# Rescheduling pass over the trunk: conditioning-section timing, layer-0 start-up order, first FFN columns, and the odd mixer's output update and merges

A Trainium2 kernel in Tile, reviewed for correctness before it was run.

## The reference

~~~python
import math
import jax
import jax.numpy as jnp
from jax import lax
import numpy as np
D_MODEL = 1024
BATCH = 1
SEQ = 1024
DEPTH = 2
N_EVEN = (DEPTH + 1) // 2
N_ODD = DEPTH // 2
RMS_EPS = 1e-6
GDN_HEADS = 4
GDN_DK = 128
GDN_DV = 128
GDN_QK_W = GDN_HEADS * GDN_DK
GDN_V_W = GDN_HEADS * GDN_DV
GDN_CONV = 4
GDN_CHUNK = 64
POOL_WINDOWS = (2, 4, 8, 16)
POOL_GROUPS = len(POOL_WINDOWS)
POOL_GROUP_W = 128
POOL_W = POOL_GROUPS * POOL_GROUP_W
EVEN_QKV = 2 * GDN_QK_W + GDN_V_W
EVEN_IN = EVEN_QKV + GDN_V_W + 2 * GDN_HEADS + POOL_W
EVEN_OUT = GDN_V_W + POOL_W
DIL_PATTERNS = ((128, 1), (512, 4), (2048, 16))
ATT_GROUPS = len(DIL_PATTERNS)
ATT_HEADS = 8
ATT_DH = 128
ATT_W = ATT_HEADS * ATT_DH
ODD_IN = ATT_GROUPS * 3 * ATT_W
ATT_BLOCK = 128
D_FF = 2816
FFN_CONV = 3
kernel_name = "hybrid_gdn_pool_dilated_alibi_convffn"
def rms_norm(x, gain):
    xf = x.astype(jnp.float32)
    y = xf * lax.rsqrt(jnp.mean(xf * xf, axis=-1, keepdims=True) + RMS_EPS)
    return (y * gain.astype(jnp.float32)).astype(x.dtype)
def l2_norm(x):
    xf = x.astype(jnp.float32)
    return xf * lax.rsqrt(jnp.sum(xf * xf, axis=-1, keepdims=True) + RMS_EPS)
def causal_dwconv(x, w):
    K, C = w.shape
    return lax.conv_general_dilated(
        x, w[:, None, :].astype(x.dtype), window_strides=(1,), padding=[(K - 1, 0)],
        dimension_numbers=("NWC", "WIO", "NWC"), feature_group_count=C)
def gated_delta_rule(q, k, v, g, beta):
    B, T, H, dk = q.shape
    dv = v.shape[-1]
    C = GDN_CHUNK
    N = T // C
    f32 = jnp.float32
    def chunks(t):
        return t.astype(f32).reshape(B, N, C, H, -1).transpose(0, 3, 1, 2, 4)
    q = chunks(q) * (dk ** -0.5)
    k = chunks(k)
    v = chunks(v)
    g = g.astype(f32).reshape(B, N, C, H).transpose(0, 3, 1, 2)
    beta = beta.astype(f32).reshape(B, N, C, H).transpose(0, 3, 1, 2)
    gc = jnp.cumsum(g, axis=-1)
    idx = jnp.arange(C)
    causal = idx[:, None] >= idx[None, :]
    strict = idx[:, None] > idx[None, :]
    diff = gc[..., :, None] - gc[..., None, :]
    decay = jnp.where(causal, jnp.exp(jnp.where(causal, diff, 0.0)), 0.0)
    kb = k * beta[..., None]
    L = jnp.where(strict, jnp.einsum("bhncd,bhnsd->bhncs", kb, k) * decay, 0.0)
    rhs = jnp.concatenate([v * beta[..., None], kb * jnp.exp(gc)[..., None]], axis=-1)
    uw = lax.linalg.triangular_solve(L, rhs, left_side=True, lower=True,
                                     unit_diagonal=True)
    u, w = uw[..., :dv], uw[..., dv:]
    intra = jnp.where(causal, jnp.einsum("bhncd,bhnsd->bhncs", q, k) * decay, 0.0)
    qg = q * jnp.exp(gc)[..., None]
    kdec = k * jnp.exp(gc[..., -1:] - gc)[..., None]
    glast = jnp.exp(gc[..., -1])
    def step(S, xs):
        qg_i, kdec_i, u_i, w_i, intra_i, gl_i = xs
        v_new = u_i - jnp.einsum("bhck,bhkv->bhcv", w_i, S)
        o_i = (jnp.einsum("bhck,bhkv->bhcv", qg_i, S)
               + jnp.einsum("bhcs,bhsv->bhcv", intra_i, v_new))
        S = S * gl_i[..., None, None] + jnp.einsum("bhck,bhcv->bhkv", kdec_i, v_new)
        return S, o_i
    xs = tuple(jnp.moveaxis(t, 2, 0) for t in (qg, kdec, u, w, intra, glast))
    S0 = jnp.zeros((B, H, dk, dv), f32)
    _, o = lax.scan(step, S0, xs)
    return o.transpose(1, 0, 3, 2, 4).reshape(B, T, H, dv)
def multiscale_pool(p, pool_w, pool_scale):
    B, T, _ = p.shape
    pf = p.astype(jnp.float32).reshape(B, T, POOL_GROUPS, POOL_GROUP_W)
    csum = jnp.cumsum(pf, axis=1)
    t1 = jnp.arange(1, T + 1, dtype=jnp.float32)
    pooled = []
    for gi, win in enumerate(POOL_WINDOWS):
        cg = csum[:, :, gi]
        lag = jnp.pad(cg, ((0, 0), (win, 0), (0, 0)))[:, :T]
        cnt = jnp.minimum(t1, float(win))[None, :, None]
        pooled.append((cg - lag) / cnt)
    pooled = jnp.stack(pooled, axis=2) - pf
    y = jnp.einsum("btgc,gcd->btgd", pooled, pool_w.astype(jnp.float32))
    return (y.reshape(B, T, POOL_W) * pool_scale.astype(jnp.float32)).astype(p.dtype)
def even_mixer(h, w_in, w_out, conv_w, a_log, dt_bias, gdn_norm, pool_w, pool_scale):
    B, T, _ = h.shape
    proj = h @ w_in
    i1 = EVEN_QKV
    i2 = i1 + GDN_V_W
    i3 = i2 + GDN_HEADS
    i4 = i3 + GDN_HEADS
    qkv, z, b_raw, a_raw, pool_in = jnp.split(proj, [i1, i2, i3, i4], axis=-1)
    qkv = jax.nn.silu(causal_dwconv(qkv, conv_w))
    q, k, v = jnp.split(qkv, [GDN_QK_W, 2 * GDN_QK_W], axis=-1)
    q = l2_norm(q.reshape(B, T, GDN_HEADS, GDN_DK))
    k = l2_norm(k.reshape(B, T, GDN_HEADS, GDN_DK))
    v = v.reshape(B, T, GDN_HEADS, GDN_DV)
    beta = jax.nn.sigmoid(b_raw.astype(jnp.float32))
    g = -jnp.exp(a_log.astype(jnp.float32)) * jax.nn.softplus(
        a_raw.astype(jnp.float32) + dt_bias.astype(jnp.float32))
    o = gated_delta_rule(q, k, v, g, beta)
    o = rms_norm(o, gdn_norm) * jax.nn.silu(
        z.astype(jnp.float32).reshape(B, T, GDN_HEADS, GDN_DV))
    o_a = o.reshape(B, T, GDN_V_W).astype(h.dtype)
    o_b = multiscale_pool(pool_in, pool_w, pool_scale)
    return jnp.concatenate([o_a, o_b], axis=-1) @ w_out
def alibi_slopes(n_heads):
    return jnp.exp2(-8.0 * jnp.arange(1, n_heads + 1, dtype=jnp.float32) / n_heads)
def dilated_band_attention(q, k, v, dil, n_back, slopes):
    B, T, H, dh = q.shape
    L = T // dil
    nb = -(-L // ATT_BLOCK)
    Lp = nb * ATT_BLOCK
    def to_sub(t):
        t = t.reshape(B, L, dil, H, dh).transpose(0, 2, 3, 1, 4)
        t = jnp.pad(t, ((0, 0), (0, 0), (0, 0), (0, Lp - L), (0, 0)))
        return t.reshape(B, dil, H, nb, ATT_BLOCK, dh)
    def band(t):
        prev = jnp.pad(t, ((0, 0), (0, 0), (0, 0), (1, 0), (0, 0), (0, 0)))[:, :, :, :nb]
        return jnp.concatenate([prev, t], axis=4)
    qb = to_sub(q)
    kb = band(to_sub(k))
    vb = band(to_sub(v))
    a = jnp.arange(ATT_BLOCK)[:, None]
    j = jnp.arange(2 * ATT_BLOCK)[None, :]
    rel = ATT_BLOCK + a - j
    blk = jnp.arange(nb)[:, None, None]
    mask = (rel >= 0) & (rel <= n_back) & ((j >= ATT_BLOCK) | (blk > 0))
    bias = -(slopes * dil)[:, None, None, None] * rel.astype(jnp.float32)
    s = jnp.einsum("brhnqd,brhnkd->brhnqk", qb, kb) + bias
    s = jnp.where(mask, s, -jnp.inf)
    m = jnp.max(s, axis=-1, keepdims=True)
    p = jnp.exp(s - m)
    l = jnp.sum(p, axis=-1, keepdims=True)
    o = jnp.einsum("brhnqk,brhnkd->brhnqd", p, vb) / l
    lse = m + jnp.log(l)
    def from_sub(t):
        t = t.reshape(B, dil, H, Lp, -1)[:, :, :, :L]
        return t.transpose(0, 3, 1, 2, 4).reshape(B, T, H, -1)
    return from_sub(o), from_sub(lse)[..., 0]
def odd_mixer(h, w_in, w_out, q_norm, k_norm):
    B, T, _ = h.shape
    slopes = alibi_slopes(ATT_HEADS)
    outs, lses = [], []
    for gi, (window, dil) in enumerate(DIL_PATTERNS):
        cols = w_in[:, gi * 3 * ATT_W:(gi + 1) * 3 * ATT_W]
        proj = (h @ cols).astype(jnp.float32).reshape(B, T, 3, ATT_HEADS, ATT_DH)
        q = rms_norm(proj[:, :, 0], q_norm) * (ATT_DH ** -0.5)
        k = rms_norm(proj[:, :, 1], k_norm)
        v = proj[:, :, 2]
        o, lse = dilated_band_attention(q, k, v, dil, window // dil, slopes)
        outs.append(o)
        lses.append(lse)
    wts = jax.nn.softmax(jnp.stack(lses), axis=0)
    o = jnp.sum(wts[..., None] * jnp.stack(outs), axis=0)
    return o.reshape(B, T, ATT_W).astype(h.dtype) @ w_out
def conv_ffn(h, w_up, conv_w, conv_b, w_down):
    up = h @ w_up
    gate, val = jnp.split(up, 2, axis=-1)
    gate = causal_dwconv(gate, conv_w) + conv_b
    return (jax.nn.silu(gate) * val) @ w_down
def setup_inputs(seed: int = 0) -> dict:
    key = jax.random.key(seed)
    ks = jax.random.split(key, 24)
    f32 = jnp.float32
    D = D_MODEL
    def nrm(k, shape, s):
        return jax.random.normal(k, shape, f32) * s
    dt = jnp.exp(jax.random.uniform(ks[10], (N_EVEN, GDN_HEADS), f32,
                                    math.log(1e-3), math.log(1e-1)))
    return {
        "x": nrm(ks[0], (BATCH, SEQ, D), 1.0),
        "c": nrm(ks[1], (BATCH, D), 1.0),
        "ada_w": nrm(ks[2], (DEPTH, D, 6 * D), 0.5 * D ** -0.5),
        "ada_b": nrm(ks[3], (DEPTH, 6 * D), 0.01),
        "norm_mix": 1.0 + nrm(ks[4], (DEPTH, D), 0.02),
        "norm_ffn": 1.0 + nrm(ks[5], (DEPTH, D), 0.02),
        "ev_w_in": nrm(ks[6], (N_EVEN, D, EVEN_IN), D ** -0.5),
        "ev_w_out": nrm(ks[7], (N_EVEN, EVEN_OUT, D), EVEN_OUT ** -0.5),
        "gdn_conv_w": nrm(ks[8], (N_EVEN, GDN_CONV, EVEN_QKV), GDN_CONV ** -0.5),
        "gdn_a_log": jnp.log(jax.random.uniform(ks[9], (N_EVEN, GDN_HEADS), f32, 1.0, 16.0)),
        "gdn_dt_bias": dt + jnp.log(-jnp.expm1(-dt)),
        "gdn_norm": 1.0 + nrm(ks[11], (N_EVEN, GDN_DV), 0.02),
        "pool_w": nrm(ks[12], (N_EVEN, POOL_GROUPS, POOL_GROUP_W, POOL_GROUP_W), POOL_GROUP_W ** -0.5),
        "pool_scale": 1.0 + nrm(ks[13], (N_EVEN, POOL_W), 0.1),
        "od_w_in": nrm(ks[14], (N_ODD, D, ODD_IN), D ** -0.5),
        "od_w_out": nrm(ks[15], (N_ODD, ATT_W, D), ATT_W ** -0.5),
        "att_q_norm": 1.0 + nrm(ks[16], (N_ODD, ATT_DH), 0.02),
        "att_k_norm": 1.0 + nrm(ks[17], (N_ODD, ATT_DH), 0.02),
        "ffn_w_up": nrm(ks[18], (DEPTH, D, 2 * D_FF), D ** -0.5),
        "ffn_conv_w": nrm(ks[19], (DEPTH, FFN_CONV, D_FF), FFN_CONV ** -0.5),
        "ffn_conv_b": nrm(ks[20], (DEPTH, D_FF), 0.01),
        "ffn_w_down": nrm(ks[21], (DEPTH, D_FF, D), D_FF ** -0.5),
    }
def reference(x, c, ada_w, ada_b, norm_mix, norm_ffn, ev_w_in, ev_w_out, gdn_conv_w,
              gdn_a_log, gdn_dt_bias, gdn_norm, pool_w, pool_scale, od_w_in, od_w_out,
              att_q_norm, att_k_norm, ffn_w_up, ffn_conv_w, ffn_conv_b, ffn_w_down):
    cs = jax.nn.silu(c)
    for i in range(DEPTH):
        mod = (cs @ ada_w[i] + ada_b[i])[:, None, :]
        sh_m, sc_m, g_m, sh_f, sc_f, g_f = jnp.split(mod, 6, axis=-1)
        hm = rms_norm(x, norm_mix[i]) * (1.0 + sc_m) + sh_m
        if i % 2 == 0:
            e = i // 2
            y = even_mixer(hm, ev_w_in[e], ev_w_out[e], gdn_conv_w[e], gdn_a_log[e],
                           gdn_dt_bias[e], gdn_norm[e], pool_w[e], pool_scale[e])
        else:
            o = i // 2
            y = odd_mixer(hm, od_w_in[o], od_w_out[o], att_q_norm[o], att_k_norm[o])
        x = x + g_m * y
        hf = rms_norm(x, norm_ffn[i]) * (1.0 + sc_f) + sh_f
        x = x + g_f * conv_ffn(hf, ffn_w_up[i], ffn_conv_w[i], ffn_conv_b[i], ffn_w_down[i])
    return x
_drawn_inputs = setup_inputs
def setup_inputs(seed=0):
    import zlib
    import numpy as np
    out = dict(_drawn_inputs(seed))
    spreads = {}
    factors = {'ada_b': 3.697,
     'norm_mix': 8.0,
     'norm_ffn': 6.731,
     'gdn_a_log': 2.943,
     'gdn_norm': 8.0,
     'pool_scale': 2.89,
     'att_q_norm': 8.0,
     'att_k_norm': 8.0,
     'ffn_conv_b': 21.677}
    for name, (base, spread) in spreads.items():
        noise = np.random.default_rng([zlib.crc32(name.encode()), seed]).standard_normal(out[name].shape)
        drawn = base * np.exp(spread * noise) if base else spread * noise
        out[name] = jnp.asarray(drawn.astype(out[name].dtype))
    for name, factor in factors.items():
        out[name] = (out[name] * factor).astype(out[name].dtype)
    return out
~~~

## The kernel before

This version passed the check below.

Parts that the change does not touch are left out, as marked.

~~~python
from contextlib import ExitStack
import concourse.bass as bass
import concourse.tile as tile
from concourse import mybir
from concourse.bass import ds
from concourse.masks import make_identity
from concourse._compat import with_exitstack
F32 = mybir.dt.float32
F32R = mybir.dt.float32r
I32 = mybir.dt.int32
AF = mybir.ActivationFunctionType
ALU = mybir.AluOpType
PSUM = bass.MemoryType.PSUM
DRAM = bass.MemoryType.DRAM
P = 128
T = 1024
D = 1024
KT = D // P
TT = T // P
HALF = 512
EPS = 1e-6
NH = 4
HA = 8
DFF = 2816
NJ = DFF // P
DILS = (1, 4, 16)
WINDOWS = (2, 4, 8, 16)
NEG = -1e30
@with_exitstack
def trunk(ctx, tc, x, c, ada_w, ada_b, norm_mix, norm_ffn, ev_w_in, ev_w_out, gdn_conv_w,
# ... lines 31 to 33 left out
    pool = lambda name, bufs=1, **kw: ctx.enter_context(tc.tile_pool(name=name, bufs=bufs, **kw))
# ... lines 35 to 45 left out
    def tmp(tag, shape, bufs, dt=F32, pl=None):
        return (pl or pt).tile(list(shape), dt, tag=tag, name=nm(tag), bufs=bufs)
    def big(dt=F32, s="big"):
        return pb.tile([P, T], dt, tag="big", name=nm(s), bufs=24)
    def mm_ps():
        return psm.tile([P, T], F32, tag="mm", name=nm("mm"))
    def s_ps():
        return pss.tile([P, HALF], F32, tag="s", name=nm("sp"))
    def raw_tile():
        return pw.tile([P, HALF], F32, tag="raw", name=nm("raw"), bufs=4)
    def t2k():
        return tmp("t2k", [P, HALF], 8)
    def fill(pl, size):
        pl.tile([P, size // 4], F32, name=nm("fill"))
    HS = [slice(0, HALF), slice(HALF, T)]
    def blk4(t):
        return [t[:, u * P:(u + 1) * P] for u in range(4)]
    MM = 0.216
    def drain(gen):
        for _ in gen:
            pass
    def weave(chain, dense):
        for need in chain:
            if callable(need):
# ... lines 70 to 72 left out
            t = 0.0
            while t < need:
                c = next(dense, None)
                if c is None:
                    break
                t += c
    pa = [None]
    back = []
    by_pool = [False]
    beat, pace, secs_done, secs_due = [0], [3], [0], [12]
    def step_back(now=False):
        beat[0] += 1
        if (now or beat[0] % pace[0] == 0) and secs_done[0] < secs_due[0] and back and next(back[0], None) is None:
            back.pop(0)
    def sections(n):
        while secs_done[0] < n:
            if next(back[0], None) is None:
                back.pop(0)
    def rsqrt(y, xv, scale, a):
        nc.vector.tensor_scalar(out=xv, in0=xv, scalar1=scale, scalar2=EPS, op0=ALU.mult, op1=ALU.add)
        yi = y.bitcast(I32)
        nc.vector.tensor_scalar(out=yi, in0=xv.bitcast(I32), scalar1=1, scalar2=-1,
# ... lines 95 to 101 left out
    ident = cst.tile([P, P], F32, name="ident")
    make_identity(nc, ident)
    ones = cst.tile([P, P], F32, name="ones")
    nc.gpsimd.memset(ones, 1.0)
    GE = ALU.is_ge
    cols = cst.tile([P, 512], F32, name="cols")
# ... lines 108 to 140 left out
    def granule(src, shape=None):
        raw = raw_tile()
        last_w[0] = nc.sync.dma_start(raw if shape is None else raw.rearrange(shape[0], **shape[1]), src)
        hi = pw.tile([P, HALF], F32R, tag="whi", name=nm("whi"), bufs=9)
        lo = pw.tile([P, HALF], F32R, tag="wlo", name=nm("wlo"), bufs=9)
        split(hi, lo, raw, lo_eng[0])
        return hi, lo
    def units_c(w, cols_):
        blocks = [[] for _ in cols_]
        for g in range(0, KT, 4):
# ... lines 151 to 154 left out
        return blocks
    def unit_c(w, c0):
        return units_c(w, (c0,))[0]
    def mm3(ps, wb, mov, first, last):
        (wh, wl), (mh, ml) = wb, mov
        nc.tensor.matmul(ps, wh, mh, start=first, stop=False)
        nc.tensor.matmul(ps, wh, ml, start=False, stop=False)
        return nc.tensor.matmul(ps, wl, mh, start=False, stop=last)
    def units(pss_, blocks, h, halves=(0, 1), ks=range(KT), half_outer=False):
        order = [(k, hf) for hf in halves for k in ks] if half_outer else [(k, hf) for k in ks for hf in halves]
        for k, hf in order:
            for ps, wb in zip(pss_, blocks):
                p = ps[hf] if isinstance(ps, list) else ps[:, HS[hf]]
                last_mm[0] = mm3(p, wb[k], (h[k][0][:, HS[hf]], h[k][1][:, HS[hf]]), k == 0, k == KT - 1)
                step_back()
                yield 3 * MM
    def update(rows, hid, gate, xt, order, wide=False, done=None):
        wb = []
        for r in rows:
            g = [granule(r[:, q * HALF:(q + 1) * HALF]) for q in range(2)]
            wb.append([(a, b) for hi, lo in g for a, b in zip(blk4(hi), blk4(lo))])
        n = len(rows)
        ps = None
        for o, hf in order:
            s = HS[hf]
            if wide:
                ps = mm_ps() if hf == 0 else ps
                p = ps[:, s]
            else:
                p = s_ps()
            for i in range(n):
                mm3(p, wb[i][o], hid[i][hf], i == 0, i == n - 1)
                if i < n - 1:
                    yield 3 * MM
            if not wide:
                nc.vector.scalar_tensor_tensor(out=xt[o][:, s], in0=p, scalar=gate[:, o:o + 1], in1=xt[o][:, s],
                                               op0=ALU.mult, op1=ALU.add)
            elif hf:
                nc.vector.scalar_tensor_tensor(out=xt[o], in0=ps, scalar=gate[:, o:o + 1], in1=xt[o],
                                               op0=ALU.mult, op1=ALU.add)
            if done:
                done(o, hf)
            step_back()
            yield 3 * MM
    BY_TILE = [(o, hf) for o in range(KT) for hf in range(2)]
    BY_HALF = [[(o, hf) for o in range(KT)] for hf in range(2)]
    def row_blocks(w, ks):
        return [w[k * P:(k + 1) * P, :] for k in ks]
    cs = cst.tile([P, KT], F32, name="cs")
    mod = [cst.tile([P, 48], F32, name=f"mod{l}") for l in range(2)]
    def ada_steps(l, secs, raw_of):
# ... lines 206 to 209 left out
        for s in secs:
# ... lines 211 to 213 left out
            for k in range(KT):
                nxt = load(s, k + 1) if k < KT - 1 else None
                if by_pool[0]:
                    nc.scalar.activation(raw if k else acc, raw, AF.Copy, scale=cs[:, k:k + 1])
                    if k:
                        nc.gpsimd.tensor_tensor(out=acc, in0=acc, in1=raw, op=ALU.add)
                elif k == 0:
                    nc.vector.tensor_scalar(out=acc, in0=raw, scalar1=cs[:, 0:1], scalar2=None, op0=ALU.mult)
                else:
                    nc.vector.scalar_tensor_tensor(out=acc, in0=raw, scalar=cs[:, k:k + 1], in1=acc,
                                                   op0=ALU.mult, op1=ALU.add)
                raw = nxt
# ... lines 226 to 228 left out
    def ada_fetch(secs):
        raws = {}
        for k in range(0, KT, 2):
            for s in secs:
                r = big(F32, "ada").rearrange("p (k n) -> p k n", k=2)
                last_w[0] = nc.sync.dma_start(r, ada_w[0].rearrange("(p k) n -> p k n", k=KT)[:, k:k + 2, s * P:s * P + HALF])
                raws[s, k], raws[s, k + 1] = r[:, 0], r[:, 1]
        return raws
    def ada_row(s, raws, ks=range(KT), acc=None):
        acc = acc or s_ps()
        for k in ks:
            nc.tensor.matmul(acc[:1], cs[:, k:k + 1], raws[s, k], start=(k == 0), stop=(k == KT - 1))
        return acc
    def ada_sum(s, raws):
        acc = tmp("ada_acc", [P, HALF], 2, pl=pa[0])
        for k in range(KT):
            if k == 0:
                nc.vector.tensor_scalar(out=acc, in0=raws[s, k], scalar1=cs[:, 0:1], scalar2=None, op0=ALU.mult)
            else:
                nc.vector.scalar_tensor_tensor(out=acc, in0=raws[s, k], scalar=cs[:, k:k + 1], in1=acc,
                                               op0=ALU.mult, op1=ALU.add)
        return acc
    def sums_of(dst, t):
        ps = s_ps()
        for d, a in zip(blk4(ps), blk4(t)):
            nc.tensor.transpose(d, a, ident)
        nc.vector.tensor_reduce(out=dst, in_=ps.rearrange("p (u f) -> p u f", u=4), axis=mybir.AxisListType.X, op=ALU.add)
    def ada_cols(l, s, acc, row=False):
        m = mod[l][:, s:s + 4]
        if row:
            r, ps = t2k(), s_ps()
            nc.scalar.copy(r[:1], acc[:1])
            for j, d in enumerate(blk4(r)):
                nc.tensor.transpose(ps[:, j:j + 1], d[:1], ident[:1, :1])
            m_ = ps[:, :4]
        else:
            m_ = m
            sums_of(m, acc)
        nc.vector.tensor_tensor(out=m, in0=m_, in1=colv(f"ada_b{l}", s, 4), op=ALU.add)
        secs_done[0] += 1
    def norm_vec(l, which):
        name, s = (("norm_mix", 0), ("norm_ffn", 24))[which]
        a = cst.tile([P, KT], F32, name=f"nA{l}{which}")
# ... lines 272 to 276 left out
    def squares():
        acc = {}
        def add(xt, k, hf, eng=None):
            s = HS[hf]
            if hf not in acc:
                acc[hf] = t2k()
                nc.scalar.activation(acc[hf], xt[k][:, s], AF.Square)
            else:
                sq = t2k()
                nc.scalar.activation(sq, xt[k][:, s], AF.Square)
                (eng or nc.vector).tensor_tensor(out=acc[hf], in0=acc[hf], in1=sq, op=ALU.add)
        return acc, add
    def row_of(rs):
        ps = s_ps()
        for u, d in enumerate(blk4(ps)):
            nc.tensor.matmul(d, rs[:, u:u + 1].to_broadcast([P, P]), ident, start=True, stop=True)
        return ps
    def rstd_row(acc, wait):
        sv, rs, sa = (tmp("rs", [P, 4], 6) for _ in range(3))
        sums_of(sv, acc)
        rsqrt(rs, sv, 1.0 / D, sa)
        yield wait
        return row_of(rs)
    def scaled(xt, k, hf, rstd, keep=False):
        t = xt[k][:, HS[hf]] if keep else t2k()
        nc.vector.tensor_tensor(out=t, in0=xt[k][:, HS[hf]], in1=rstd, op=ALU.mult)
        return t
    def moved(t, vec, h, k, hf):
        a, b = vec
        s = HS[hf]
        hh, hl = h[k]
        if k % 2:
            nc.scalar.activation(hh[:, s], t, AF.Identity, scale=a[:, k:k + 1], bias=b[:, k:k + 1])
        ac = nc.scalar.activation(t, t, AF.Identity, scale=a[:, k:k + 1], bias=b[:, k:k + 1])
        if not k % 2:
            nc.vector.tensor_copy(hh[:, s], t)
        return ac, (nc.vector if k % 2 else nc.gpsimd).tensor_tensor(out=hl[:, s], in0=t, in1=hh[:, s], op=ALU.subtract)
    def normed(xt, vec, h, hf, rstd, ks=range(KT), keep=False):
        for k in ks:
            moved(scaled(xt, k, hf, rstd, keep), vec, h, k, hf)
    def norm(xt, vec, h, hf, acc, wait=(2.5, 5.8), keep=False, apart=0.0):
        yield wait[0]
        rstd = yield from rstd_row(acc[hf], wait[1])
        for k in range(KT):
            normed(xt, vec, h, hf, rstd, (k,), keep)
            yield apart
    osp = dram.tile([8, P, T], F32, name="osp")
    osp2 = dram.tile([4, P, T], F32, name="osp2")
    osc = [dram.tile([T, HA, 130], F32, name=f"os{g}") for g in range(3)]
    xs = [dram.tile([KT, P, T], F32, name=f"xs{i}") for i in range(4)]
    hid_d = [dram.tile([NJ, P, T], F32, name=f"hid{l}") for l in range(2)]
# ... lines 328 to 330 left out
    def reload(d):
# ... lines 332 to 334 left out
        return xt
    def edge_start(rows, hid, gate, xt, keep=None):
        acc, add = squares()
        def done(o, hf):
# ... lines 339 to 342 left out
        return acc, tl, len(rows) * KT
    def edge_end(acc, tl, xt, vec, h, keep=None):
        weave(norm(xt, vec, h, 0, acc, keep=keep is not None, apart=1.3), tl)
        drain(tl)
        return acc
    def edge(rows, hid, gate, xt, vec, h, keep=None):
        acc, tl, n = edge_start(rows, hid, gate, xt, keep)
        for _ in range(n):
# ... lines 351 to 360 left out
    def even():
# ... lines 362 to 364 left out
        vec = cst.tile([P, KT], F32, name="nA00"), mod[0][:, 0:8]
# ... lines 366 to 368 left out
        with tc.tile_pool(name="pe", bufs=1) as pe:
# ... lines 370 to 386 left out
            def tri(name, op, base, cm, step):
                t = pe.tile([P, P], F32, name=name)
# ... lines 389 to 396 left out
            for b in (16, 32):
                m = pe.tile([P, P], F32, name=f"m{b}")
# ... lines 399 to 407 left out
            m_diag = pe.tile([P, 8, 16], F32, name="m_diag")
# ... lines 409 to 412 left out
            eye16 = pe.tile([64, 256], F32, name="eye16")
# ... lines 414 to 417 left out
            cnt = pe.tile([P, 16], F32, name="cnt")
            for i in range(16):
                nc.gpsimd.memset(cnt[:, i:i + 1], float(i + 1))
            nc.vector.reciprocal(cnt, cnt)
            rab = et("rab", 1, (P, KT, 8))
            wp = et("wp", 1, (P, 4, P))
            pr = et("pr", 1, (P, 2, NH))
            ssx = small("ssx", 2)
            for t in range(TT):
                for q in range(2):
                    nc.scalar.activation(t2k(), xrs[t, q], AF.Square, accum_out=ssx[:, t, q:q + 1])
            turned = [None]
            def turn_x(hf):
                for k in range(KT):
                    ps = s_ps()
                    for u, d in enumerate(blk4(ps)):
                        r = xrs[hf * 4 + u, k // 4]
                        nc.tensor.transpose(d, r[:, k % 4 * P:(k % 4 + 1) * P], ident)
                    turned[0] = nc.vector.tensor_copy(xt[k][:, HS[hf]], ps)
            def rstd_first():
                sv, rs, sa = (tmp("rs8", [P, TT], 3, pl=pe) for _ in range(3))
                nc.vector.tensor_tensor(out=sv, in0=ssx[:, :, 0], in1=ssx[:, :, 1], op=ALU.add)
                turned[0] = rsqrt(rs, sv, 1.0 / D, sa)
                return [row_of(rs[:, hf * 4:hf * 4 + 4]) for hf in range(2)]
            def scale_col(q):
                cq = slice(q * 4, q * 4 + 4)
                nc.vector.scalar_tensor_tensor(out=vec[0][:, cq], in0=mod[0][:, 8 + q * 4:12 + q * 4], scalar=1.0,
                                               in1=colv("norm_mix", q * 4, 4), op0=ALU.add, op1=ALU.mult)
            def more_h():
                h.extend((big(F32R, "hh"), big(F32R, "hl")) for _ in range(4))
            turn_x(0)
            turn_x(1)
            with tc.issue_after(turned[0].ins):
                rstd0, rstd1 = rstd_first()
                row8 = ada_row(8, raws)
            ts = [scaled(xt, k, 0, rstd0) for k in range(4)]
            with tc.issue_after(turned[0].ins):
                sum0 = ada_sum(0, raws)
            first = units_c(w, (0, 512))
            turn_first()
            ada_cols(0, 8, row8, True)
            ada_cols(0, 0, sum0)
            scale_col(0)
            raws = ada_fetch((12, 4))
            more_h()
            for k, t in enumerate(ts):
                turned[0] = moved(t, vec, h, k, 0)[1]
            drain(units([pq, pk], first, h, (0,), range(4)))
            with tc.issue_after(last_mm[0].ins):
                row4 = ada_row(4, raws, range(4))
            normed(xt, vec, h, 1, rstd1, range(4))
            drain(units([pq, pk], first, h, (1,), range(2)))
            with tc.issue_after(last_mm[0].ins):
                ada_row(4, raws, range(4, KT), row4)
            with tc.issue_after(turned[0].ins):
                sum12 = ada_sum(12, raws)
            ts = [scaled(xt, k, 0, rstd0) for k in range(4, KT)]
            ada_cols(0, 12, sum12)
            ada_cols(0, 4, row4, True)
            scale_col(1)
            more_h()
            drain(units([pq, pk], first, h, (1,), range(2, 4)))
            for k, t in enumerate(ts):
                moved(t, vec, h, 4 + k, 0)
            normed(xt, vec, h, 1, rstd1, range(4, KT - 1))
            res["h"] = moved(scaled(xt, KT - 1, 1, rstd1), vec, h, KT - 1, 1)[0]
            last_ada = last_w[0].ins
            wab = [tmp("g2", [P, HALF], 13, F32R, pl=pe).rearrange("p (k c) -> p k c", k=4) for _ in range(2)]
            with tc.issue_after(last_ada):
                turns = [load_cols(g, et("g2", 13)[:, :P], nc.sync) for g in cols_rest]
                nc.sync.dma_start(rab, w[:, 2048:2056].rearrange("(k p) c -> p k c", p=P))
# ... lines 489 to 603 left out
            def pool_map(g, m):
                ob = big()
                for hf in range(2):
                    ps = s_ps()
                    nc.tensor.matmul(ps, wp[:, g, :], m[:, HS[hf]], start=True, stop=True)
                    nc.scalar.activation(ob[:, HS[hf]], ps, AF.Copy, scale=colv("pool_scale", g))
                nc.scalar.dma_start(osp[4 + g], ob)
            gate = mod[0][:, 16:24]
            def dense():
                qs_[0] = conv_silu(pq, 0)
                with tc.issue_after(res["h"].ins):
                    for c0 in plan[:2]:
                        fetched[c0] = unit_c(w, c0)
                yield from gates()
                ready.add("gates")
                ks_[0] = conv_silu(pk, 4)
                ready.add(("k", 0))
                ps = yield from unit(1024)
                vs_[0] = conv_silu(ps, 8)
                ready.add(("in", 0))
                back.append(ada_steps(0, range(16, 48, 4), raw_tile))
                back.append(ada_steps(1, range(0, 48, 4), raw_tile))
                with tc.issue_after(res["gt"].ins):
                    step_back(True)
                    step_back(True)
                for hd in range(1, NH):
                    while ("go", hd) not in ready:
                        yield None
                    ps = yield from unit(512 + hd * P)
                    ks_[hd] = conv_silu(ps, 4 + hd)
                    ready.add(("k", hd))
                    ps = yield from unit(hd * P)
                    qs_[hd] = conv_silu(ps, hd)
                    ps = yield from unit(1024 + hd * P)
                    vs_[hd] = conv_silu(ps, 8 + hd)
                    ready.add(("in", hd))
                    yield from z_unit(hd - 1)
                while ("go", NH) not in ready:
# ... lines 642 to 644 left out
                for g in range(4):
# ... lines 646 to 648 left out
                    m = pool_in(g, ps)
                sections(6)
                with tc.issue_after(last_w[0].ins):
                    o01 = [[granule(osp[i][:, s]) for s in HS] for i in range(2)]
                    res["x"] = reload(xs[0])
                upd = update(row_blocks(ev_w_out[0], (0, 1)), o01, gate, res["x"], BY_TILE, wide=True)
                for _ in range(4):
                    yield next(upd)
                o45 = [from_dram(osp[i]) for i in (4, 5)]
                yield from upd
                pool_map(3, m)
                upd = update(row_blocks(ev_w_out[0], (4, 5)), o45, gate, res["x"], BY_TILE, wide=True)
                for _ in range(12):
                    yield next(upd)
                o67 = [from_dram(osp[i]) for i in (6, 7)]
                yield from upd
                res["o67"] = o67
            ltd = [dram.tile([64, 16 * P + 16], F32, name=f"lt{i}") for i in range(NH)]
            ztd = [dram.tile([TT, P, 16], F32, name=f"zt{i}") for i in range(NH)]
# ... lines 668 to 763 left out
            def head_mid(hd):
# ... lines 765 to 822 left out
                L, H = slice(0, 64), slice(64, P)
# ... lines 824 to 889 left out
            def head_out(hd):
# ... lines 891 to 913 left out
                else:
                    for bt in range(2):
# ... lines 916 to 918 left out
                        hl.append((hi, lo))
                    res[hd] = hl
            def mix(main, side, every):
                for n, need in enumerate(main):
# ... lines 923 to 928 left out
            def chains():
                yield lambda: "gates" in ready
                yield 2.0
                res["rest"]()
                yield lambda: ("in", 0) in ready
                ready.add(("go", 1))
                yield 8.0
                res["sums"]()
                yield 2.0
                yield from head_keys(0)
                for hd in range(NH):
                    yield from head_mid(hd)
                    yield from mix(head_loop(hd), head_keys(hd + 1) if hd < NH - 1 else iter(()), 2)
                    yield from head_out(hd)
                    ready.add(("go", hd + 2))
            dn = dense()
            weave(chains(), dn)
            drain(dn)
            xt = res["x"]
            h2 = h_tiles()
            sections(12)
            vec2 = norm_vec(0, 1)
            acc = edge(row_blocks(ev_w_out[0], (6, 7, 2, 3)), [*res["o67"], res[2], res[3]], gate, xt, vec2, h2, xs[2])
            return xt, h2, vec2, acc
    def ffn(l, xt, h, vec, acc, vec_next):
        gate = mod[l][:, 40:48]
        wu, wd = ffn_w_up[l], ffn_w_down[l]
        with tc.tile_pool(name=f"pf{l}", bufs=1) as pf:
            fill(pf, 64)
            def taps(t, src, j, dst, frm):
# ... lines 959 to 963 left out
            def now(t, src, j):
                nc.scalar.activation(t, src, AF.Identity, scale=colv(f"fw{l}", 44 + j), bias=colv(f"fb{l}", j))
            def conv(t, gp, j):
                now(t, gp, j)
# ... lines 968 to 975 left out
            def act(t, vps, j):
                nc.scalar.activation(t, t, AF.Silu)
                for hf in range(2):
                    last_act[0] = nc.vector.tensor_tensor(out=t[:, HS[hf]], in0=t[:, HS[hf]], in1=vps[hf], op=ALU.mult)
                nc.sync.dma_start(hid_d[l][j], t)
            def gate_tile(name="ft", dt=F32):
                return tmp("ft", [P, T], 3, pl=pf)
            def ext(dt=F32R, name="ext"):
                return pf.tile([P, T], dt, tag="ext", name=nm(name), bufs=8)
            def wu_gate(j):
                return unit_c(wu, j * P)
            def wu_val(j):
                return unit_c(wu, DFF + j * P)
            def first_two():
                gp, vp = mm_ps(), mm_ps()
                g, v = ([[p[:, s] for s in HS], [s_ps(), None]] for p in (gp, vp))
                wb = [wu_gate(0), wu_val(0), wu_gate(1), wu_val(1)]
                t = [gate_tile(), gate_tile()]
                d = units([gp, vp, g[1], v[1]], wb, h, (0,))
                weave(norm(xt, vec, h, 1, acc, (4.5, 6.0), keep=True), d)
                drain(d)
                drain(units([gp], wb[:1], h, (1,)))
                for hf in range(2):
                    conv_half(t[0], g[0], 0, hf)
                conv_half(t[1], g[1], 1, 0)
                drain(units([vp], wb[1:2], h, (1,)))
                act(t[0], v[0], 0)
                sums = h_sums()
                g[1][1] = s_ps()
                drain(units([[None, g[1][1]]], wb[2:3], h, (1,)))
                conv_half(t[1], g[1], 1, 1)
                v[1][1] = s_ps()
                drain(units([[None, v[1][1]]], wb[3:], h, (1,)))
                act(t[1], v[1], 1)
                return sums
            KH = KT // 2
            def h_sums():
                for k in range(KH):
                    (b11, b12), (b21, b22) = ([t[:, s] for s in HS] for t in (xt[k], xt[k + KH]))
                    for out, x, y in ((b11, b12, b11), (b12, b22, b12), (b22, b22, b11), (b21, b21, b22)):
                        nc.vector.tensor_tensor(out=out, in0=x, in1=y, op=ALU.subtract)
# ... lines 1017 to 1020 left out
                def packed(tl):
                    return tl[:, HS[0]], tl[:, HS[1]]
                def first():
                    for k in range(KH):
                        put("t2", k, xt[k + KH][:, HS[1]], packed(ext()), nc.gpsimd if k % 2 else nc.vector)
                def rest():
# ... lines 1027 to 1030 left out
                    for k in range(KH):
                        put("t4", k, xt[k + KH][:, HS[0]], packed(big(F32R, "t4")), nc.gpsimd if k % 2 else nc.vector)
                    for name, ks, hf in (("b11", range(KH), 0), ("b21", range(KH, KT), 0), ("b22", range(KH, KT), 1)):
                        t[name] = [tuple(a[:, HS[hf]] for a in h[k]) for k in ks]
                    return t
                first()
                return rest
            def w_sums(j):
# ... lines 1039 to 1053 left out
                def put(name, src):
                    hi = pw.tile([P, HALF], F32R, tag="whi", name=nm("whi"), bufs=9)
                    lo = pw.tile([P, HALF], F32R, tag="wlo", name=nm("wlo"), bufs=9)
# ... lines 1057 to 1066 left out
            def up(j, b, a):
                def half_mm():
                    return mm_ps()[:, HS[0]]
                def prod(ps, wa, hb):
                    for k in range(KH):
                        mm3(ps, a[wa][k], b[hb][k], k == 0, k == KH - 1)
                        step_back()
                    return ps
                def plus(out, t, ps):
                    nc.vector.tensor_tensor(out=out, in0=t, in1=ps, op=ALU.add)
                g, t, u, v = gate_tile(), gate_tile(), t2k(), t2k()
                nc.scalar.copy(u, prod(half_mm(), "a11", "b11"))
                plus(g[:, HS[0]], u, prod(s_ps(), "a12", "b21"))
                plus(u, u, prod(s_ps(), "s2", "t2"))
                p5 = prod(half_mm(), "s1", "t1")
                plus(g[:, HS[1]], u, p5)
                plus(u, u, prod(s_ps(), "s3", "t3"))
                plus(v, u, p5)
                plus(g[:, HS[1]], g[:, HS[1]], prod(s_ps(), "s4", "b22"))
                plus(u, u, prod(s_ps(), "a22", "t4"))
                conv(t, g, j)
                act(t, (u, v), j)
            sums = first_two()
            a = w_sums(2)
            if l == 0:
                secs_due[0], pace[0] = 24, 14
                with tc.issue_after(last_act[0].ins):
                    step_back(True)
                    step_back(True)
            b = sums()
            for j in range(2, NJ):
                nxt = w_sums(j + 1) if j < NJ - 1 else None
                if nxt is None:
                    hid = [from_dram(hid_d[l][i]) for i in (0, 1)]
                up(j, b, a)
                a = nxt
            xt = reload(xs[2 + l])
            pace[0], by_pool[0] = 2, True
            for j in range(0, NJ - 4, 2):
                if j:
                    hid = [from_dram(hid_d[l][i]) for i in (j, j + 1)]
                drain(update(row_blocks(wd, (j, j + 1)), hid, gate, xt, BY_TILE))
            js = range(NJ - 4, NJ)
            last = row_blocks(wd, js), [from_dram(hid_d[l][j], ext) for j in js], gate, xt
            if vec_next is None:
                return last_out(*last)
            sections(24)
            h2 = h_tiles()
            v = vec_next()
            acc = edge(*last, v, h2)
            return xt, h2, v, acc
    def odd(xt, h, vec, acc):
        w = od_w_in[0]
        gate = mod[1][:, 16:24]
        ready, res, qks, vss = set(), {}, {}, {}
        spill(xs[1], xt)
        lo_eng[0] = nc.vector
        with tc.tile_pool(name="po", bufs=1) as po:
# ... lines 1125 to 1127 left out
            bm = po.tile([P, 3, P], F32, name="bm")
            bd = po.tile([P, P], F32, name="bd")
# ... lines 1130 to 1135 left out
            par = po.tile([P, 2], F32, name="par")
# ... lines 1137 to 1146 left out
            gq = po.tile([P, 1], F32, name="gq")
# ... lines 1148 to 1237 left out
            def dense():
                for i, (g, hp) in enumerate(todo):
# ... lines 1240 to 1242 left out
                    if (g, hq) not in vd:
                        wg = section(g, "v", hq)
                        for b2 in range(4):
# ... lines 1246 to 1257 left out
                            v = big(F32, "v")
                            nc.scalar.copy(v, ps)
                            if b2 == 0:
                                vd[(g, hq)] = dram.tile([T, HALF], F32, name=f"vd{g}{hq}")
# ... lines 1262 to 1273 left out
                            if turn:
                                run_turn(1)
                            yield c
                        turn.append([10, i, b2, qk_norm(ps)])
                lo_eng[0] = nc.gpsimd
                with tc.issue_after(last_w[0].ins):
                    res["x"] = reload(xs[1])
                o = [[granule(osp2[i][:, s]) for s in HS] for i in range(2)]
                for ks in ((0, 1), (2, 3)):
                    upd = update(row_blocks(od_w_out[0], ks), o, gate, res["x"], BY_TILE, wide=True)
                    for n, c in enumerate(upd):
                        if turn:
                            run_turn(1)
                        if n == 4 and ks[0] == 0:
                            o = [from_dram(osp2[i]) for i in (2, 3)]
                        yield c
                while ("half", 3) not in ready:
                    yield None
                acc2, tl, n = edge_start(row_blocks(od_w_out[0], (4, 5, 6, 7)), res["m2"] + res["m3"], gate, res["x"], xs[3])
                for _ in range(n):
                    yield next(tl)
                res["edge"] = acc2, tl
            def attend(i, need):
                g, hp = todo[i]
# ... lines 1298 to 1302 left out
                def scores(n):
# ... lines 1304 to 1310 left out
                    for blk in (b2 * 2, b2 * 2 + 1):
                        ks = [blk]
                        if (g == 0 and blk > 0) or (g == 1 and blk % 2 == 1):
                            ks = [blk - 1, blk]
                        nc.tensor.matmul(ps[:, at:at + len(ks) * P], qks[i][0][:, hh, blk * P:(blk + 1) * P],
# ... lines 1316 to 1374 left out
                ready.add(("att", i))
            def merge(hp, need):
                o = None
                if hp == 2:
# ... lines 1379 to 1407 left out
                def turn_o(t2):
                    ps = s_ps()
                    for d, m in zip(blk4(ps), blk4(mos[t2])):
                        nc.tensor.transpose(d, m, ident)
                    s = slice(t2 * 256, (t2 + 1) * 256)
                    if hp < 2:
                        og = t2k()
                        nc.scalar.copy(og, ps)
                        for hh in range(2):
                            nc.sync.dma_start(osp2[hp * 2 + hh][:, s], og[:, hh * 256:(hh + 1) * 256])
# ... lines 1418 to 1427 left out
                        turn_o(t2 - 1)
                        if t2 == 2:
                            ready.add(("half", hp))
                        yield need / 2
            def chains():
                last = len(todo) - 1
                for i in range(last):
                    yield lambda: (i, 0) in ready
                    yield from attend(i, 1.7)
                    if i == 5:
                        yield from merge(0, 2.0)
                        yield from merge(1, 2.0)
                other = merge(2, 0)
                for n, need in enumerate(attend(last, 1.3)):
                    yield need
                    if n % 2:
                        next(other, None)
                drain(other)
                yield from merge(3, 2.4)
            dn = dense()
            weave(chains(), dn)
            drain(dn)
            lo_eng[0] = nc.gpsimd
            xt = res["x"]
            h2 = h_tiles()
            vec2 = norm_vec(1, 1)
            acc, tl = res["edge"]
            edge_end(acc, tl, xt, vec2, h2, xs[3])
            return xt, h2, vec2, acc
    def out_tile(xt, tt):
        xo = big(F32, "xo")
        for q in range(2):
            ps = s_ps()
            for k, d in enumerate(blk4(ps)):
                nc.tensor.transpose(d, xt[q * 4 + k][:, tt * P:(tt + 1) * P], ident)
            (nc.scalar.copy if q else nc.vector.tensor_copy)(xo[:, HS[q]], ps)
            nc.sync.dma_start(out[0, tt * P:(tt + 1) * P, HS[q]], xo[:, HS[q]])
            yield 0.6
    def last_out(rows, hid, gate, xt):
        wb = [[granule(r[:, q * HALF:(q + 1) * HALF]) for q in range(2)] for r in rows]
        wb = [[b for hi, lo in g for b in zip(blk4(hi), blk4(lo))] for g in wb]
        def quarter(q):
            s = slice(q * 256, (q + 1) * 256)
# ... lines 1471 to 1488 left out
    with tc.tile_pool(name="pa", bufs=1) as pa[0]:
# ... lines 1490 to 1493 left out
_INS = ['x', 'c', 'ada_w', 'ada_b', 'norm_mix', 'norm_ffn', 'ev_w_in', 'ev_w_out', 'gdn_conv_w',
        'gdn_a_log', 'gdn_dt_bias', 'gdn_norm', 'pool_w', 'pool_scale', 'od_w_in', 'od_w_out',
        'att_q_norm', 'att_k_norm', 'ffn_w_up', 'ffn_conv_w', 'ffn_conv_b', 'ffn_w_down']
_OUTS = [((1, T, D), 'float32')]
def kernel(**inputs):
# ... lines 1499 to 1505 left out
    for name in _INS:
        a = _np.ascontiguousarray(inputs[name])
        arrays[f"in_{name}_dram"] = a
        args.append(nc.dram_tensor(f"in_{name}_dram", a.shape, _mybir.dt.from_np(a.dtype), kind="ExternalInput").ap())
    for i, (shape, dtype) in enumerate(_OUTS):
        dt = _mybir.dt.from_np(_np.dtype(dtype))
        args.append(nc.dram_tensor(f"out_{i}_dram", shape, dt, kind="ExternalOutput").ap())
# ... lines 1513 to 1517 left out
~~~

## The change

The change moves work off busy engines and critical stretches without altering the arithmetic. The remaining conditioning sections start later, and the two FFN gate sections of layer 0 are deferred into the FFN. At start-up, half of the conditioning row product goes ahead of the norm row on TensorE, and ScalarE shares the transposed-x copies. The first FFN weights are fetched by contraction half, one value product takes an idle wide PSUM tile, the odd mixer's wide update is split between ScalarE and GpSimd, and the second merge moves one attention step later.

~~~diff
--- before.py
+++ after.py
@@ -78,9 +78,9 @@
                 t += c
     pa = [None]
     back = []
     by_pool = [False]
-    beat, pace, secs_done, secs_due = [0], [3], [0], [12]
+    beat, pace, secs_done, secs_due = [0], [3], [0], [4]
     def step_back(now=False):
         beat[0] += 1
         if (now or beat[0] % pace[0] == 0) and secs_done[0] < secs_due[0] and back and next(back[0], None) is None:
             back.pop(0)
@@ -188,8 +188,12 @@
                     yield 3 * MM
             if not wide:
                 nc.vector.scalar_tensor_tensor(out=xt[o][:, s], in0=p, scalar=gate[:, o:o + 1], in1=xt[o][:, s],
                                                op0=ALU.mult, op1=ALU.add)
+            elif wide == "apart":
+                t = t2k()
+                nc.scalar.activation(t, p, AF.Copy, scale=gate[:, o:o + 1])
+                nc.gpsimd.tensor_tensor(out=xt[o][:, s], in0=xt[o][:, s], in1=t, op=ALU.add)
             elif hf:
                 nc.vector.scalar_tensor_tensor(out=xt[o], in0=ps, scalar=gate[:, o:o + 1], in1=xt[o],
                                                op0=ALU.mult, op1=ALU.add)
             if done:
@@ -236,9 +240,9 @@
         return raws
     def ada_row(s, raws, ks=range(KT), acc=None):
         acc = acc or s_ps()
         for k in ks:
-            nc.tensor.matmul(acc[:1], cs[:, k:k + 1], raws[s, k], start=(k == 0), stop=(k == KT - 1))
+            last_mm[0] = nc.tensor.matmul(acc[:1], cs[:, k:k + 1], raws[s, k], start=(k == 0), stop=(k == KT - 1))
         return acc
     def ada_sum(s, raws):
         acc = tmp("ada_acc", [P, HALF], 2, pl=pa[0])
         for k in range(KT):
@@ -288,9 +292,9 @@
         return acc, add
     def row_of(rs):
         ps = s_ps()
         for u, d in enumerate(blk4(ps)):
-            nc.tensor.matmul(d, rs[:, u:u + 1].to_broadcast([P, P]), ident, start=True, stop=True)
+            last_mm[0] = nc.tensor.matmul(d, rs[:, u:u + 1].to_broadcast([P, P]), ident, start=True, stop=True)
         return ps
     def rstd_row(acc, wait):
         sv, rs, sa = (tmp("rs", [P, 4], 6) for _ in range(3))
         sums_of(sv, acc)
@@ -425,16 +429,19 @@
             ssx = small("ssx", 2)
             for t in range(TT):
                 for q in range(2):
                     nc.scalar.activation(t2k(), xrs[t, q], AF.Square, accum_out=ssx[:, t, q:q + 1])
-            turned = [None]
+            turned = [None] * 2
             def turn_x(hf):
                 for k in range(KT):
                     ps = s_ps()
                     for u, d in enumerate(blk4(ps)):
                         r = xrs[hf * 4 + u, k // 4]
-                        nc.tensor.transpose(d, r[:, k % 4 * P:(k % 4 + 1) * P], ident)
-                    turned[0] = nc.vector.tensor_copy(xt[k][:, HS[hf]], ps)
+                        last_mm[0] = nc.tensor.transpose(d, r[:, k % 4 * P:(k % 4 + 1) * P], ident)
+                    if hf and k % 2:
+                        turned[1] = nc.scalar.copy(xt[k][:, HS[hf]], ps)
+                    else:
+                        turned[0] = nc.vector.tensor_copy(xt[k][:, HS[hf]], ps)
             def rstd_first():
                 sv, rs, sa = (tmp("rs8", [P, TT], 3, pl=pe) for _ in range(3))
                 nc.vector.tensor_tensor(out=sv, in0=ssx[:, :, 0], in1=ssx[:, :, 1], op=ALU.add)
                 turned[0] = rsqrt(rs, sv, 1.0 / D, sa)
@@ -446,15 +453,19 @@
             def more_h():
                 h.extend((big(F32R, "hh"), big(F32R, "hl")) for _ in range(4))
             turn_x(0)
             turn_x(1)
-            with tc.issue_after(turned[0].ins):
+            with tc.issue_after(last_mm[0].ins):
+                row8 = ada_row(8, raws, range(4))
+            with tc.issue_after(last_mm[0].ins), tc.issue_after(turned[0].ins):
                 rstd0, rstd1 = rstd_first()
-                row8 = ada_row(8, raws)
+            with tc.issue_after(last_mm[0].ins):
+                ada_row(8, raws, range(4, KT), row8)
             ts = [scaled(xt, k, 0, rstd0) for k in range(4)]
             with tc.issue_after(turned[0].ins):
                 sum0 = ada_sum(0, raws)
-            first = units_c(w, (0, 512))
+            with tc.issue_after(turned[1].ins):
+                first = units_c(w, (0, 512))
             turn_first()
             ada_cols(0, 8, row8, True)
             ada_cols(0, 0, sum0)
             scale_col(0)
@@ -622,14 +633,13 @@
                 vs_[0] = conv_silu(ps, 8)
                 ready.add(("in", 0))
                 back.append(ada_steps(0, range(16, 48, 4), raw_tile))
                 back.append(ada_steps(1, range(0, 48, 4), raw_tile))
-                with tc.issue_after(res["gt"].ins):
-                    step_back(True)
-                    step_back(True)
                 for hd in range(1, NH):
                     while ("go", hd) not in ready:
                         yield None
+                    if hd == 2:
+                        secs_due[0] = 10
                     ps = yield from unit(512 + hd * P)
                     ks_[hd] = conv_silu(ps, 4 + hd)
                     ready.add(("k", hd))
                     ps = yield from unit(hd * P)
@@ -945,9 +955,9 @@
             weave(chains(), dn)
             drain(dn)
             xt = res["x"]
             h2 = h_tiles()
-            sections(12)
+            sections(10)
             vec2 = norm_vec(0, 1)
             acc = edge(row_blocks(ev_w_out[0], (6, 7, 2, 3)), [*res["o67"], res[2], res[3]], gate, xt, vec2, h2, xs[2])
             return xt, h2, vec2, acc
     def ffn(l, xt, h, vec, acc, vec_next):
@@ -981,19 +991,15 @@
             def gate_tile(name="ft", dt=F32):
                 return tmp("ft", [P, T], 3, pl=pf)
             def ext(dt=F32R, name="ext"):
                 return pf.tile([P, T], dt, tag="ext", name=nm(name), bufs=8)
-            def wu_gate(j):
-                return unit_c(wu, j * P)
-            def wu_val(j):
-                return unit_c(wu, DFF + j * P)
             def first_two():
                 gp, vp = mm_ps(), mm_ps()
                 g, v = ([[p[:, s] for s in HS], [s_ps(), None]] for p in (gp, vp))
-                wb = [wu_gate(0), wu_val(0), wu_gate(1), wu_val(1)]
+                wb = units_c(wu, (0, DFF, P, DFF + P))
                 t = [gate_tile(), gate_tile()]
                 d = units([gp, vp, g[1], v[1]], wb, h, (0,))
-                weave(norm(xt, vec, h, 1, acc, (4.5, 6.0), keep=True), d)
+                weave(norm(xt, vec, h, 1, acc, (8.0, 6.0), keep=True), d)
                 drain(d)
                 drain(units([gp], wb[:1], h, (1,)))
                 for hf in range(2):
                     conv_half(t[0], g[0], 0, hf)
@@ -1003,9 +1009,9 @@
                 sums = h_sums()
                 g[1][1] = s_ps()
                 drain(units([[None, g[1][1]]], wb[2:3], h, (1,)))
                 conv_half(t[1], g[1], 1, 1)
-                v[1][1] = s_ps()
+                v[1][1] = mm_ps()[:, HS[0]]
                 drain(units([[None, v[1][1]]], wb[3:], h, (1,)))
                 act(t[1], v[1], 1)
                 return sums
             KH = KT // 2
@@ -1088,9 +1094,9 @@
                 act(t, (u, v), j)
             sums = first_two()
             a = w_sums(2)
             if l == 0:
-                secs_due[0], pace[0] = 24, 14
+                secs_due[0], pace[0] = 24, 9
                 with tc.issue_after(last_act[0].ins):
                     step_back(True)
                     step_back(True)
             b = sums()
@@ -1279,9 +1285,9 @@
                 with tc.issue_after(last_w[0].ins):
                     res["x"] = reload(xs[1])
                 o = [[granule(osp2[i][:, s]) for s in HS] for i in range(2)]
                 for ks in ((0, 1), (2, 3)):
-                    upd = update(row_blocks(od_w_out[0], ks), o, gate, res["x"], BY_TILE, wide=True)
+                    upd = update(row_blocks(od_w_out[0], ks), o, gate, res["x"], BY_TILE, wide="apart")
                     for n, c in enumerate(upd):
                         if turn:
                             run_turn(1)
                         if n == 4 and ks[0] == 0:
@@ -1433,11 +1439,10 @@
                 last = len(todo) - 1
                 for i in range(last):
                     yield lambda: (i, 0) in ready
                     yield from attend(i, 1.7)
-                    if i == 5:
-                        yield from merge(0, 2.0)
-                        yield from merge(1, 2.0)
+                    if i in (5, 6):
+                        yield from merge(i - 5, 2.0)
                 other = merge(2, 0)
                 for n, need in enumerate(attend(last, 1.3)):
                     yield need
                     if n % 2:
~~~

## The check

The check is the build for the chip, then a run in the instruction-level simulator with its race detector on. The run must end, and the outputs must be finite and agree with the reference within bounds. The ways it can end:

A. it passes
B. a data race: two accesses to the same memory (SBUF, PSUM or DRAM) that nothing orders, a PSUM bank conflict among them
C. a semaphore race: a wait that different increments can meet, or an increment or clear that is not ordered with a wait and can change what the wait sees
D. deadlock or hang: instructions wait on each other for ever, whether the build finds the cycle, the simulator stops, or the run times out
E. NaN or inf turns up in an output or on the way
F. wrong values: finite, but they differ from the reference by more than the check allows
G. a read of memory that was never written or still holds another tile's data, or an access out of bounds
H. the build refuses the kernel: no space, an operand or instruction that the hardware rules do not allow, or a check of the builder such as low-precision accumulation
I. the chip stops the program with an error

## The review, before the run

**Conditioning sections (highest consequence).** The start-up calls `ada_cols` for sections 8, 0, 12 and 4, so `secs_done` is 4. With `secs_due` at 4, `step_back` does nothing until `hd == 2` raises it to 10.
- `sections(6)` still precedes the first `update` that reads `mod[0][:, 16:24]`. Sections 16 and 20 are the fifth and sixth.
- `sections(10)` covers 16, 20, 24, 28, 32 and 36. `norm_vec(0, 1)` starts at column 24 and needs shift and scale, columns 24 to 39, so ten is exact.
- Columns 40 to 47 are the FFN gate, read only by `update` and `edge` after the `up` loop. Each `up` makes 7 products of 4 beats, which is 28. Twenty trips give 560 beats, or about 62 steps at pace 9, plus two forced steps.
- Two sections need 20 steps, so both are traced long before the first read. The nine down pairs add 144 beats at pace 2, about 72 steps, and `sections(24)` closes the rest.

**Raw slots.** The generator now pauses mid-layer across `edge`, `first_two` and `w_sums(2)`, but between two sections, so it holds no `raw` tile there. A granule uses one raw at a time.

**Start-up PSUM.** `row8` is now first written before `rstd0` and `rstd1`; the same three tiles stay live. Its accumulation group stays open while `row_of` writes other banks, and the `start` of those matmuls clears only their own bank (the Trainium skill, "PSUM — Partial Sum Buffer"). `start=(k == 0)` and `stop=(k == KT - 1)` remain right for the split ranges. Every `issue_after` edge points to an instruction traced earlier, so these edges by themselves close no cycle. The nested pair covers TensorE and VectorE separately.

**`turn_x`.** Odd k of half 1 is copied by ScalarE and the rest by VectorE. Each `xt[k]` half has one writer. `turned[1]` is set before `units_c` uses it.

**`first_two`.** `units_c(wu, (0, DFF, P, DFF + P))` returns blocks in the old order of `wb`: gate 0, value 0, gate 1, value 1. Eight granules are live against nine `whi`/`wlo` slots, as before. The preceding edge's granules have all their reads traced earlier.
- `v[1][1] = mm_ps()[:, HS[0]]` is first written after `conv_half` has read both halves of `gp` and `act(t[0], v[0], 0)` has read `vp`, so a wide slot can free. It is a `[P, HALF]` view, as `half_mm` uses.
- The longer norm wait totals 14 of about 20.7 units of dense work, and `drain(d)` finishes the remainder.
- `wu_gate` and `wu_val` have no remaining visible caller.

**Wide "apart" update.** The string is truthy, so `ps` is still allocated at `hf == 0`. ScalarE reads one 512-column half, which is one bank, while TensorE may write the other. GpSimd reads only SBUF `t` and `xt`, which it must since it cannot touch PSUM. `xt[o][:, s] + gate * p` is the same expression, at most with one extra rounding. The later VectorE update in `edge_start` is a tracked dependency on `xt`.

**t2k slots.** "Apart" adds one transient tile of eight, written by ScalarE and last read by the next traced instruction. A deadlock would need the attention chain and `qk_norm` to hold all eight across a yield. Those bodies are not shown, so this place deserves the least trust.

**Merge order.** `merge(1)` runs after `attend(6)`. Dense reads `osp2` only after every `todo` item, and the chain follows dense through `(i, 0) in ready`. An item's q and k alone cost about 41 units, so dense should not outrun the chain by five items. Both merges are traced before `granule(osp2[i])`.

**Build rules.** No new SBUF tag appears, and a ScalarE `Copy` with a per-partition scale from PSUM is already used in `pool_map`. The new use of the values returned by `transpose` and `scalar.copy` as instruction handles is plausible.

Chances: A 91%, B 1%, C 0.5%, D 3.5%, E 0.5%, F 1%, G 1%, H 1.3%, I 0.2%.

Forecast: A

## The result

The version passed the check. It also gave the right result on a Trainium2 chip.

## Which parts matter

Each of these was run through the same check:

- the change without its part at lines 82 to 192 (from `beat, pace, secs_done, secs_due = [0], [3], [0], [12]`) of the kernel before: passed the check
- the change without its part at lines 240 to 429 (from `nc.tensor.matmul(acc[:1], cs[:, k:k + 1], raws[s, k], start=(k == 0), `) of the kernel before: was refused by the build ("IndexError: list assignment index out of range /   line 1519, in kernel: trunk(tc, *args) /   line 1495, in trunk: xt, h, vec, acc = even()")
- the change without its part at lines 435 to 456 (from `nc.tensor.transpose(d, r[:, k % 4 * P:(k % 4 + 1) * P], ident)`) of the kernel before: passed the check

## Why

The version passed in the simulator and gave the right result on the chip. The code shows why at the places that carried the risk.

**Conditioning sections.** The start-up calls `ada_cols` for sections 8, 0, 12 and 4, so `secs_done` is 4.
- `sections(6)` makes sure of 16 and 20, which fill the columns of `gate = mod[0][:, 16:24]` before the first `update` of the even mixer.
- `sections(10)` makes sure of 24, 28, 32 and 36 too. `norm_vec(0, 1)` starts at column 24 and, by the reference's shift and scale, uses two spans of eight columns, up to 39.
- Columns 40 to 47 are needed only as the FFN gate. By the visible count the 20 trips of `up` make 560 beats, about 62 steps at pace 9. Two sections are estimated at about 20 steps, because the body of `ada_steps` is partly left out.

A slip such as `sections(9)` would leave columns 36 to 39 to whatever `step_back` had already done, with a read of unwritten bytes if it had not reached them (not run).

The run without the part at lines 82 to 192 keeps `secs_due` at `[12]` until `hd == 2`, and it passed. The early limit of 4 therefore decides when sections are issued, not whether the values are right.

**The odd mixer's update.** In `wide="apart"`, ScalarE reads `p`, one 512-column half, into a `t2k` tile. GpSimd then adds that tile into `xt[o][:, s]` and touches only SBUF. Each half is a full 2 KiB bank, so TensorE's writes to the other half go to another bank. Tile orders each read behind the matmuls that wrote it.

In the run that left out this branch, `"apart"` is truthy and falls through to `elif hf:`, the old whole-tile update. That run passed too, so both forms hold. Handing `p` to GpSimd directly would break the rule that GpSimd cannot access PSUM (not run).

**Start-up order.** `row8` is built in two calls with `start=(k == 0), stop=(k == KT - 1)`. `start` is therefore set only in the first call and `stop` only in the second. The `row_of` matmuls in between write other one-bank tiles and cannot clear `row8`'s bits. Restarting `row8` at k = 4 would discard half the sum (not run). The run without the part at lines 435 to 456 keeps the old order and passed, so this order is not needed for the result.

**The handle list.** `turned = [None] * 2` is needed by `turned[1] = nc.scalar.copy(xt[k][:, HS[hf]], ps)`. Leaving out the part that holds it gave `IndexError: list assignment index out of range` in `even()`. By the visible code the first such assignment is in `turn_x(1)` at k = 1.

**The wide tile in `first_two`.** `v[1][1] = mm_ps()[:, HS[0]]` follows, in code order, the `conv_half` calls that read `gp` and the `act(t[0], v[0], 0)` that reads `vp`. Whichever wide tile holds the slot is read out by earlier code, so the new tile does not wait on something behind it.

**The later merge.** `merge(1)` writes `osp2[2]` and `osp2[3]`. The odd mixer's dense generator reads them only after all of `todo`, in `from_dram(osp2[i]) for i in (2, 3)`. The passing run shows that the merge is traced first. The margin is an estimate.

**Not settled.** The parts from line 622 on were not left out one by one. The slack in `t2k`, `raw` and the PSUM pools rests on the full run, since the bodies of `attend`, `qk_norm` and `ada_steps` and the PSUM pool sizes are left out in whole or in part.

## On a chip

Here the chip run also gave the right result, so nothing about correctness is left open for that run. Whether the new order is faster is not shown by anything above. In general the Trainium skill, "PSUM — Partial Sum Buffer", says the chip raises no error when one group's start clears another group's bits; that fault shows only as wrong numbers.

## The review in hindsight

The forecast was right. The step that decided it was counting sections against their readers: four at start-up, six before the even gate, ten before `norm_vec(0, 1)`, and the gate columns left to the 560 beats of `up`. The slot and bank arguments for `row8`, `v[1][1]` and the "apart" branch also held.

There are three small points. For `turned[1]` the review checked that it is "set before `units_c` uses it" and called the `scalar.copy` handle plausible. The run with a part left out shows that the build also depends on the length of the list, and the review never says that `[None] * 2` and the new assignment belong together.

The phrase "with one extra rounding" was asserted without support: nothing shown says how VectorE rounds between its two operations.

The old limit of 12 fell at the end of the first `ada_steps` generator (four plus eight sections), while the new limit of 10 falls inside it. The review saw this difference.

## What to carry to other kernels

When background work is delayed, number its units and match each forced catch-up call against the columns that the next reader takes. When a new branch is selected by a string in place of a flag, check what older branches do with that truthy value; here the old branch still gave the right result. When an accumulation is split around other matmuls, check that start and stop each occur once, on the first and the last matmul, and that the matmuls between write another bank. A reordering can hold in both orders, as the passing run with the old start-up order showed.
